# A change to a kernel

A Trainium2 kernel in raw Bass. Each change is traced through the code before it is run; then its result is given, and at the end why.

## The inputs

From the reference program:

~~~python
D_MODEL = 1024
BATCH = 1
SEQ = 512
DEPTH = 2
CONF_WIDTH = 512
CONF_KERNEL = 31
SC_WIDTH = 512
SC_KERNEL = 3
MLA_HEADS = 8
QK_NOPE = 64
QK_ROPE = 32
V_HEAD = 64
Q_LORA = 384
KV_LORA = 256
MLA_WIDTH = MLA_HEADS * V_HEAD
ROPE_THETA = 10000.0
Q_BLOCK = 128
N_BRANCH = 3
LN_EPS = 1e-5
RMS_EPS = 1e-6
DEEPNORM_ALPHA = (2 * DEPTH) ** 0.25
DEEPNORM_BETA = (8 * DEPTH) ** -0.25
ADA_SCALE = 0.5
IN_SIZES = (2 * CONF_WIDTH, CONF_WIDTH, 3 * SC_WIDTH, SC_WIDTH, Q_LORA, KV_LORA, QK_ROPE, MLA_WIDTH, N_BRANCH * D_MODEL)
D_IN = 2 * CONF_WIDTH + CONF_WIDTH + 3 * SC_WIDTH + SC_WIDTH + Q_LORA + KV_LORA + QK_ROPE + MLA_WIDTH + N_BRANCH * D_MODEL
CTX_LEN = 256
GRID_W = 64
N_MIXERS = 2
EXPAND = 2
D_INNER = EXPAND * D_MODEL
MLSTM_HEADS = 4
MLSTM_HEAD_DIM = D_INNER // MLSTM_HEADS
CHUNK = 64
CONV_K = 3
FOURIER_GROUPS = 8
FOURIER_GROUP_DIM = D_INNER // FOURIER_GROUPS
N_MLSTM_LAYERS = (DEPTH + 1) // 2
N_FOURIER_LAYERS = DEPTH // 2
EPS = 1e-6
H = MLSTM_HEADS
def setup_inputs(seed=0):
    out = dict(first_inputs(seed))
    for name, value in second_inputs(seed + 1).items():
        if name != "x":
            out[name + "_2"] = value
    return out
def setup_inputs(seed=0):
    import zlib
    import numpy as np
    out = dict(_drawn_inputs(seed))
    spreads = {}
    factors = {'b_ada': 8.0,
     'conv_a_w': 2.808,
     'conv_a_b': 8.0,
     'ln_a_g': 8.0,
     'ln_a_b': 8.0,
     'q_norm_g': 8.0,
     'kv_norm_g': 8.0,
     'w_uq': 8.0,
     'w_ukv': 4.372,
     'w_c_out': 4.558,
     'm_conv_b_2': 3.446,
     'm_b_i_2': 8.0}
    for name, (base, spread) in spreads.items():
        noise = np.random.default_rng([zlib.crc32(name.encode()), seed]).standard_normal(out[name].shape)
        drawn = base * np.exp(spread * noise) if base else spread * noise
        out[name] = __import__('jax').numpy.asarray(drawn.astype(out[name].dtype))
    for name, factor in factors.items():
        out[name] = (out[name] * factor).astype(out[name].dtype)
    return out
~~~

## The kernel

This version passes the check below. Parts that the changes do not touch are left out, as marked.

~~~python
from contextlib import ExitStack
import numpy as np
import concourse.bass as bass
from concourse import mybir
F32 = mybir.dt.float32
F32R = mybir.dt.float32r
I32 = mybir.dt.int32
ACT = mybir.ActivationFunctionType
ALU = mybir.AluOpType
AX = mybir.AxisListType.X
D = 1024
KT = D // 128
S = 512
L1 = 2
# ... lines 15 to 19 left out
ALPHA = (2 * L1) ** 0.25
# ... lines 21 to 44 left out
BASE_A = L1 * PER_LAYER
# ... lines 46 to 52 left out
for _l in range(L1):
# ... lines 54 to 80 left out
def program(nc, io, known):
    ctx = ExitStack()
    with ctx:
# ... lines 84 to 91 left out
        R_H, R_U, R_W = 0, 16 * KB, 48 * KB
# ... lines 93 to 96 left out
        uH, uL = at(R_U, [128, KT, S], F32R), at(R_U + 16 * KB, [128, KT, S], F32R)
# ... lines 98 to 123 left out
        tmp = [at(R_T + T * i, [128, S]) for i in range(5)]
# ... lines 125 to 156 left out
        banks = [ctx.enter_context(nc.psum_tensor(f"bank{i}", [128, 512], F32)) for i in range(8)]
        x_park = nc.dram_tensor("x_park", [KT, 128, S], F32, kind="Internal").ap()
        pe_done, act_done, dve_done = sem("pe_done"), sem("act_done"), sem("dve_done")
# ... lines 160 to 272 left out
        P, A, Dn = cp.when, ca.when, cd.when
# ... lines 274 to 302 left out
        ADA_ORDER = [list(dict.fromkeys(stream_tile(l, g, which, tile) for which, g, tile, _, _ in ADA_PRODUCTS[l])) for l in range(L1)]
        ADA_TILE = [[ADA_ORDER[l].index(stream_tile(l, g, which, tile)) for which, g, tile, _, _ in ADA_PRODUCTS[l]] for l in range(L1)]
        ADA_DONE = [[max(m for m, t in enumerate(tiles) if t == k) for k in range(len(order))] for tiles, order in zip(ADA_TILE, ADA_ORDER)]
        ADA_BEFORE = (0, len(ADA_ORDER[0]))
        UKV_BLOCKS = [B_UKV(l) + k for l in range(L1) for k in range(2)]
        def by_head(raw): return raw[:].rearrange("p (h t c) -> p h t c", h=HEADS, t=2)
        @block.sync
        def _(sp):
# ... lines 311 to 358 left out
            for l in range(L1):
# ... lines 360 to 377 left out
        def _(pool):
# ... lines 379 to 409 left out
            for l in range(L1):
# ... lines 411 to 440 left out
        def _(act):
# ... lines 442 to 516 left out
            for l in range(L1):
# ... lines 518 to 620 left out
                def units(step, middle):
                    if step == 0:
                        middle()
# ... lines 624 to 630 left out
                    middle()
# ... lines 632 to 727 left out
                for q in range(4):
                    for n in range(6 if q else 0):
                        merge_gate(2 * q + n // 3, n % 3)
                        if l == L1 - 1 and q == 1:
# ... lines 732 to 742 left out
                for j in range(KT):
# ... lines 744 to 749 left out
                    if l < L1 - 1:
# ... lines 751 to 762 left out
                if l < L1 - 1:
# ... lines 764 to 769 left out
                if l == L1 - 1:
# ... lines 771 to 774 left out
            for j in range(KT):
                act.wait_ge(dve_done, Dn(L1 - 1, "x_norm", j))
                if j >= 3:
                    act.wait_ge(pe_done, P("n0", "sq", j - 3))
                act.activation(sq_t[j % 3][:], x[:, j, :], ACT.Square, bias=V("ln_b", L1 - 1, j)).then_inc(act_done, a("n0", "sq", j))
            norm_std(S, KT, ("n0",), bank=5)
            split_to(AB["gates", 0] + 1 + RING)
            for j in range(KT // 2):
                layer_out(L1 - 1, j)
            for j in range(KT):
                norm_high(uH, j, S, ada[:, 2, j:j + 1], ("n0",))
                if j + KT // 2 < KT:
                    layer_out(L1 - 1, j + KT // 2)
            def xm_out(h, c, middle=None):
# ... lines 789 to 801 left out
                if middle:
                    middle()
# ... lines 804 to 1110 left out
        def _(dve):
# ... lines 1112 to 1172 left out
            def scaled_vectors():
                for l in range(L1):
# ... lines 1175 to 1204 left out
            def first_low(j):
# ... lines 1206 to 1211 left out
                low(uL[:, j, :], tmp[U_TMP[j % 3]][:], uH[:, j, :], 0, "uL", j)
# ... lines 1213 to 1229 left out
            def norm_recip(cols, label, tmp=tmp):
                wa(*label, "std")
                if cols == S:
                    dve.reciprocal(tmp[2][:, 0:S // 4], tmp[2][:, 0:S // 4]).then_inc(dve_done, d(*label, "rstd"))
                    wp(*label, "spread")
# ... lines 1235 to 1237 left out
            def norm_parts(tiles, hi, lo, js, cols, shift, label, tmp=tmp, ready=None, rstd=None):
                def low_part(j):
                    wa(*label, "uH", j)
                    dve.scalar_tensor_tensor(lo[:, j, :], tmp[3 + j % 2][:, 0:cols], shift(j), hi[:, j, :].bitcast(F32),
                                             ALU.add, ALU.subtract).then_inc(dve_done, d(*label, "uL", j))
                for j in js:
                    if j >= 2:
                        wd(*label, "uL", j - 2)
# ... lines 1246 to 1292 left out
            for l in range(L1):
# ... lines 1294 to 1303 left out
                for j in range(KT + 1 if l else 0):
                    if j < KT:
                        if j >= 3:
                            wd(l, "uL", j - 3)
                        dve.scalar_tensor_tensor(tmp[U_TMP[j % 3]][:], x[:, j, :], scale1[:, 0, j:j + 1], banks[6][:], ALU.mult, ALU.mult)\
                            .then_inc(dve_done, d(l, "u", j))
                    if j:
                        wa(l, "uH", j - 1)
                        dve.scalar_tensor_tensor(uL[:, j - 1, :], tmp[U_TMP[(j - 1) % 3]][:], scale1[:, 1, j - 1:j], uH[:, j - 1, :].bitcast(F32),
                                                 ALU.add, ALU.subtract).then_inc(dve_done, d(l, "uL", j - 1))
# ... lines 1314 to 1319 left out
                wp(l, "q", "spread")
# ... lines 1321 to 1398 left out
                def units(step, middle):
                    if step == 0:
                        middle()
# ... lines 1402 to 1408 left out
                    middle()
# ... lines 1410 to 1474 left out
                wp(l, "a", "spread")
# ... lines 1476 to 1516 left out
                if l + 1 < L1:
# ... lines 1518 to 1521 left out
                for j in range(KT):
# ... lines 1523 to 1531 left out
                    if l == L1 - 1 and j == 4:
                        norm_scales(3, 0)
                        norm_recip(CTX, ("nc",), ctx_tmp)
                    if l == L1 - 1 and j == 1:
                        clear_gates()
                    if l == L1 - 1 and j in (5, 6):
# ... lines 1538 to 1542 left out
                if l == L1 - 1:
# ... lines 1544 to 1546 left out
                if l == L1 - 1:
                    frames()
                wp(l, "x", "spread")
            for j in range(KT):
                x_norm(L1 - 1, j)
# ... lines 1552 to 1554 left out
            norm_parts(x, uH, uL, range(KT), S, lambda j: ada[:, 2, j:j + 1], ("n0",), ready=lambda j: (L1 - 1, "y", j), rstd=banks[5])
# ... lines 1556 to 1809 left out
            norm_parts(x, uH, uL, range(KT), S, lambda j: ada[:, 4, j:j + 1], ("n1",), rstd=banks[3])
# ... lines 1811 to 1877 left out
        def _(pe):
# ... lines 1879 to 1885 left out
            def chunk(out, tiles, label, ends=(), middle=None):
                for n, (b, s, xh, xl) in enumerate(tiles):
                    if n == len(tiles) // 2 and middle:
                        middle()
# ... lines 1890 to 1892 left out
                    mm = product(out, wh, wl, xh, xl, n == 0, n == len(tiles) - 1)
                    if b in ends and n + 1 < len(tiles) and tiles[n + 1][0] != b:
                        mm.then_inc(pe_done, p("block", b))
                mm.then_inc(pe_done, p(*label))
                if tiles[-1][0] in ends:
                    cp.also("block", tiles[-1][0])
                for b in ends:
                    if b in [PER_LAYER * l + ADA_FOLD for l in range(L1)]:
                        fold_quarters(b // PER_LAYER)
            def u_chunk(bank, b, label, middle=None):
                chunk(bank[:], [(b, k, uH[:, k, :], uL[:, k, :]) for k in range(KT)], label, (b,), middle)
            def key_rope_chunk(l, middle):
                b = B_KR(l)
                pe.wait_ge(weights_lo, b + 1)
                for k in range(KT):
                    if k == KT // 2 and middle:
                        middle()
                    both = hi_of(b)[:, k * 128:(k + 1) * 128]
                    pe.matmul(banks[7][:], both, uH[:, k, :], start=(k == 0), stop=False)
                    mm = pe.matmul(banks[7][:], both, uL[:, k, :], start=False, stop=(k == KT - 1))
                mm.then_inc(pe_done, p(l, "k_rope"))
                cp.also("block", b)
            def first_chunks(out, b, labels, ready, xh=uH, xl=uL):
                for k in range(KT):
                    pe.wait_ge(dve_done, ready(k))
                    for n, bank in enumerate(out):
                        if k == 0:
                            pe.wait_ge(weights_lo, b + n + 1)
                        wh, wl = w_at(b + n, k)
                        mm = product(bank[:], wh, wl, xh[:, k, :], xl[:, k, :], k == 0, k == KT - 1)
                        if k == KT - 1:
                            mm.then_inc(pe_done, p(*labels[n]))
                            cp.also("block", b + n)
            def first_four(banks, labels):
                def step(k, n):
                    pe.wait_ge(dve_done, Dn(0, "uL", k))
                    if k == 0:
                        pe.wait_ge(weights_lo, n + 1)
                    mm = product(banks[n][:], *w_at(n, k), uH[:, k, :], uL[:, k, :], k == 0, k == KT - 1)
                    if k == KT - 1:
                        mm.then_inc(pe_done, p(*labels[n]))
                        cp.also("block", n)
                def steps(*pairs):
                    for k, n in pairs:
                        step(k, n)
                stay_busy(14)
                first_rows_of(0)
                stay_busy(2)
                first_columns(0)
                stay_busy(8)
                steps((0, 0), (0, 1), (1, 0), (1, 1))
                first_rows_of(1)
                steps((0, 2))
                first_columns(1)
                steps((1, 2), (2, 0), (2, 1), (2, 2), (3, 0), (3, 1), (3, 2))
                first_rows_of(2)
                steps((0, 3))
                first_columns(2)
                steps((1, 3), (2, 3), (3, 3), *((4, n) for n in range(4)), (5, 0))
                first_rows_of(3)
                steps((5, 1))
                first_columns(3)
                steps((5, 2), (5, 3), *((k, n) for k in (6, 7) for n in range(4)))
            def fold_quarters(l):
                pe.wait_ge(dve_done, Dn("ada_quarters", l))
                n = 16 * (11, 13)[l]
                pe.matmul(banks[7][:, 0:n], fold[:], ada_quarters[:, 0:n], start=True, stop=True).then_inc(ada_taken, 1)
            def sum_rows(bank, tile, n, j, label):
                pe.matmul(bank[:], ones[:], tile, start=(j == 0), stop=(j == n - 1)).then_inc(pe_done, p(*label))
            def sum_quarters(bank, tile, first, last, label):
                for j in range(4):
                    mm = pe.matmul(bank[32 * j:32 * j + 32, 0:128], ones[:, 0:32], tile[:, 128 * j:128 * (j + 1)], start=first, stop=last)
                mm.then_inc(pe_done, p(*label))
            def spread(bank, quarters, label):
                pe.wait_ge(dve_done, Dn(*label, "rstd"))
                for j in range(4):
                    row = ident[:, 32 * j:32 * j + 1].to_broadcast([128, 32])
                    for m in range(4):
                        mm = pe.matmul(bank[32 * m:32 * (m + 1), 128 * j:128 * (j + 1)], row, quarters[:, 0:128], start=True, stop=True)
                mm.then_inc(pe_done, p(*label, "spread"))
# ... lines 1973 to 1985 stand in the diff
                    pe.wait_ge(act_done, A(*label, "sq", j))
                    if tmp is sq_t:
                        sum_quarters(banks[bank], sq_t[j % 3], j == 0, j == KT - 1, (*label, "sq", j))
                        continue
                    tile = tmp[j % 2]
                    pe.matmul(banks[bank][:, 0:cols], ones[:], tile[:, 0:cols], start=(j == 0), stop=(j == KT - 1))\
                        .then_inc(pe_done, p(*label, "sq", j))
            def sums_of_two(label, total, square):
                pe.wait_ge(dve_done, Dn(*label, "added", KT - 2))
                sum_quarters(banks[3], total, True, False, (*label, "sq_first"))
                pe.wait_ge(act_done, A(*label, "sq", KT - 1))
                sum_quarters(banks[3], square, False, True, (*label, "sq", KT - 1))
            def first_rows_of(g):
                if g:
                    pe.wait_ge(dve_done, Dn("first_out", g - 1))
                for k in range(KT):
                    if k % 4 == 0:
                        pe.wait_ge(shift_landed[g][k // 4], 16)
                        pe.wait_ge(scale_landed[g][k // 4], 16)
                    for j in range(4):
                        tile = ada_first[g][(SHIFT, SCALE)[j // 2]][k // 4][:, k % 4, 128 * (j % 2):128 * (j % 2 + 1)]
                        mm = pe.matmul(banks[7][32 * j:32 * j + 32, 0:128], c_act[:, k, 0:1].to_broadcast([128, 32]), tile,
                                       start=(k == 0), stop=(k == KT - 1))
                mm.then_inc(pe_done, p("first_rows", g))
            def first_columns(g):
                if g == 0:
                    pe.wait_ge(ident_landed, 16)
                pe.wait_ge(dve_done, Dn("first_rows", g))
                pe.transpose(banks[7][:, 128:256], first_rows[g][:], ident[:]).then_inc(pe_done, p("first_columns", g))
            def stay_busy(n):
                for _ in range(n):
                    pe.matmul(banks[5][:, 0:128], ones[:], ones[:], start=True, stop=True)
            pe.wait_ge(dve_done, Dn("c_act"))
            for l in range(L1):
                if l:
                    keep_busy(5, 1)
                    spread(banks[6], tmp[2], (l - 1, "x"))
                    keep_busy(5, 2)
                turn = lambda: spread(banks[2], tmp[2], (l, "q"))
                if l:
                    first_chunks(banks[0:2], B_QL(l), [(l, "q_lat", j) for j in range(2)], lambda k: Dn(l, "uL", k))
                    u_chunk(banks[4], B_QL(l) + 2, (l, "q_lat", 2))
                    u_chunk(banks[3], B_KVL(l), (l, "kv_lat", 0))
                else:
                    first_four([banks[0], banks[1], banks[4], banks[3]], [*((l, "q_lat", j) for j in range(3)), (l, "kv_lat", 0)])
                    u_chunk(banks[6], B_KVL(l) + 1, (l, "kv_lat", 1))
                for j in range(3):
                    pe.wait_ge(act_done, A(l, "q_lat_sq", j))
                    sum_quarters(banks[2], tmp[U_TMP[j]], j == 0, j == 2, (l, "q_sq", j))
                if l:
                    u_chunk(banks[6], B_KVL(l) + 1, (l, "kv_lat", 1), turn)
                key_rope_chunk(l, None if l else turn)
                pe.wait_ge(act_done, A(l, "q_std"))
                for j in range(2):
                    pe.wait_ge(act_done, A(l, "kv_lat_sq", j))
                    if j == 0:
                        pe.wait_ge(dve_done, Dn(l, "qn", 2))
                    sum_rows(banks[2], tmp[j % 2][:], 2, j, (l, "kv_sq", j))
                for k in range(3):
                    pe.wait_ge(dve_done, Dn(l, "qnL", k))
                    if k == 0:
                        pe.wait_ge(weights_lo, B_UQ(l) + 1)
                    mm = product(banks[Q_BANK[0]][:], *w_at(B_UQ(l), k), qnH[:, k, :], qnL[:, k, :], k == 0, k == 2)
                mm.then_inc(pe_done, p(l, "q", 0))
                for h in range(1, HEADS):
                    if h >= 4:
                        pe.wait_ge(act_done, A(l, "q", h - 4))
                        pe.wait_ge(dve_done, Dn(l, "q_pe", h - 4))
                    tiles = [(B_UQ(l) + (3 * h + k) // 8, (3 * h + k) % 8, qnH[:, k, :], qnL[:, k, :]) for k in range(3)]
                    ends = [B_UQ(l) + i for i in range(3) if 3 * h <= 8 * i + 7 < 3 * h + 3]
                    chunk(banks[Q_BANK[h % 4]][:], tiles, (l, "q", h), ends)
                pe.wait_ge(dve_done, Dn(l, "knL", 1))
                b = B_UKV(l)
                for n in range(HEADS // 2):
                    if n == 0:
                        pe.wait_ge(dve_done, Dn(l, "k_rope"))
                    if n >= 2:
                        pe.wait_ge(act_done, A(l, "k", 2 * n - 3))
                    chunk(banks[KV_BANK[n % 2]][:], [(b + k, n, knH[:, k, :], knL[:, k, :]) for k in range(2)], (l, "k", n))
                for t in range(4):
# ... lines 2066 to 2106 left out
                def units(step, middle):
                    if step == 0:
                        middle()
# ... lines 2110 to 2113 left out
                    middle()
# ... lines 2115 to 2125 left out
                    units(2 * j, mid)
                    def mid(j=j):
                        pe.wait_ge(dve_done, Dn(l, "a", j - 1) if j else Dn(l, "q_pe", 7))
                        u_chunk(banks[1], B_A(l) + 2 * j + 1, (l, "a1", j))
                    units(2 * j + 1, mid)
                for j in range(NA):
                    for k, name in enumerate(("xb", "gc", "gb", "bg")):
                        def mid(j=j, k=k, name=name):
                            if name == "xb":
                                if j:
                                    pe.wait_ge(dve_done, Dn(l, "bc", j - 1))
                                else:
                                    pe.wait_ge(act_done, A(l, "a2", NA - 1))
                            if name == "gc":
                                pe.wait_ge(dve_done, Dn(l, "bsilu", j - 1) if j else Dn(l, "a", NA - 1))
                            if name == "gb":
                                pe.wait_ge(act_done, A(l, "xb", j))
                            if name == "bg":
                                pe.wait_ge(dve_done, Dn(l, "bp", j))
                            u_chunk(banks[k % 2], B_B(l) + 4 * j + k, (l, name, j))
                        units(8 + 4 * j + k, mid)
                for j in range(NA):
                    def mid(j=j):
                        if j >= 2:
                            pe.wait_ge(dve_done, Dn(l, "ag", j - 2))
                        else:
                            pe.wait_ge(dve_done, Dn(l, ("bc", "bsilu")[j], NA - 1))
                        u_chunk(banks[j % 2], B_AG(l) + j, (l, "ag", j))
                    units(24 + j, mid)
                for j in range(NA):
                    def mid(j=j):
                        pe.wait_ge(dve_done, Dn(l, "csilu", j - 2) if j >= 2 else Dn(l, "ag", 2 + j))
                        u_chunk(banks[j % 2], B_CG(l) + j, (l, "cg", j))
                    units(28 + j, mid)
                def merge(jj, k, middle=None):
                    n = 3 * jj + k
                    b = B_Y(l) + 9 * (jj // 2) + 3 * (jj % 2) + k
                    pe.wait_ge(*((act_done, A(l, "mg", *divmod(n - 2, 3))) if n >= 2 else (dve_done, Dn(l, "csilu", 2 + n))))
                    u_chunk(banks[n % 2], b, (l, "mg", jj, k), middle)
                for j in range(NA):
                    if j == 2:
                        turn_unit(31)
                    pe.wait_ge(dve_done, Dn(l, "tap", j, TAPS_A - 1))
                    sum_rows(banks[7], a_acc[:, j, :], NA, j, (l, "a_mean_", j))
                cp.also(l, "a_mean")
                pv_pair(15)
                merge(0, 0)
                for j in range(NA):
                    pe.wait_ge(act_done, A(l, "a_sq", j))
                    if j == 0:
                        pe.wait_ge(act_done, A(l, "exp", 30))
                    sum_quarters(banks[3], a_sq_t[j], j == 0, j == NA - 1, (l, "a_sq", j))
                merge(0, 1, lambda: spread(banks[3], tmp[2], (l, "a")))
                for q in range(4):
                    for c in range(2):
                        for k in range(3):
                            if q or c or k > 1:
                                merge(2 * q + c, k)
                    for c in range(2):
                        jj = 2 * q + c
                        for k in range(3):
                            n = 3 * jj + k
                            if n == 0:
                                pe.wait_ge(dve_done, Dn(l, "aL", NA - 1))
                                pe.wait_ge(dve_done, Dn(l, "a_cent", NA - 1))
                                pe.wait_ge(act_done, A(l, "a_std"))
                                pe.wait_ge(act_done, A(l, "probs_t", 31))
                                pe.wait_ge(act_done, A(l, "o", 15))
                            if n >= 5:
                                pe.wait_ge(dve_done, Dn(l, "gy", *divmod(n - 5, 3)))
                            b, half = B_Y(l) + 9 * q + 6 + (3 * c + k) // 2, (3 * c + k) % 2
                            xh, xl = ((aH, aL), (bH, bL), (cH, cL))[k]
                            chunk(banks[2 + n % 5][:], [(b, 4 * half + i, xh[:, i, :], xl[:, i, :]) for i in range(NA)],
                                  (l, "yb", jj, k), (b,) if half else ())
                pe.wait_ge(act_done, A(l, "mg", KT - 1, 2))
                first_chunks(banks[0:2], B_O(l), [(l, "wo", j) for j in range(2)], lambda k: Dn(l, "mL", k), mH, mL)
                for j in range(2, KT):
                    pe.wait_ge(dve_done, Dn(l, "r", j - 2))
                    chunk(banks[j % 2][:], [(B_O(l) + j, k, mH[:, k, :], mL[:, k, :]) for k in range(KT)], (l, "wo", j), (B_O(l) + j,))
                    if l == L1 - 1 and 2 <= j <= 4:
# ... lines 2206 to 2213 stand in the diff
            def pair(b, slots, lat, con, bank_pair, label, free, end, middle=None):
                latents, context = bank_pair
                for f in free:
                    pe.wait_ge(*f)
                pe.wait_ge(weights_lo, b + 1)
                for n, s in enumerate(slots):
                    if n == len(slots) // 2 and middle:
                        middle()
                    wh, wl = w_at(b, s)
                    first, last = n == 0, n == len(slots) - 1
                    product(banks[latents][:], wh, wl, *lat(n), first, last)
                    mm = product(banks[context][:, 0:CTX], wh, wl, *con(n), first, last)
                mm.then_inc(pe_done, p(*label))
                if end:
                    cp.also("block", b)
            def gate(kt, lat, con, label, free):
                for f in free:
                    pe.wait_ge(*f)
                h, last = label[1], label == ("gate_k", MH - 1, NC - 1)
                w = gate_w[h % 2][:, kt, :]
                for n in range(2):
                    pe.matmul(banks[7][0:GATE_ROWS, :], w, lat[n], start=False, stop=(last and n == 1))
                    mm = pe.matmul(banks[6][0:GATE_ROWS, 0:CTX], w, con[n], start=False, stop=(last and n == 1))
                mm.then_inc(pe_done, p(*label))
            def start_gates():
                pe.wait_ge(dve_done, Dn("gate_zero"))
                pe.wait_ge(dve_done, Dn(L1 - 1, "x_norm", KT - 1))
                pe.matmul(banks[7][:], gate_zero[:], vec[0:32, 0:512], start=True, stop=False)
                pe.matmul(banks[6][:, 0:CTX], gate_zero[:], vec[0:32, 0:CTX], start=True, stop=False)
            def xm(h, c, middle=None):
                if h == 0:
                    free = [(act_done, A("xm", 0, 0))] if c == 3 else []
                elif h == 1 and c < 3:
                    free = [(act_done, A("xm", *((0, 2), (0, 1), (1, 0))[c]))]
                elif c == 0:
                    free = [(act_done, A("xm", h - 1, 3))]
                elif c == 1 and h > 1:
                    free = [(dve_done, Dn("qcL", h - 1, 2))]
                elif c == 3 and h == 1:
                    free = [(dve_done, Dn("qcL", 0, 2))]
                else:
                    free = [(act_done, A("xm", h, c - 1))]
                pair(AB["x", h, c], range(KT), lambda k: (uH[:, k, :], uL[:, k, :]), lambda k: (cH2[:, k, :], cL2[:, k, :]),
                     X_BANK(h, c), ("xm", h, c), free, True, middle)
            def gate_x(h, c):
                pe.wait_ge(act_done, A("xm", h, c))
                if c == 0:
                    pe.wait_ge(dve_done, Dn("gate_w", h))
                for bank, first, n in ((banks[7], CTX, S // 2), (banks[6], 0, CTX // 2)):
                    for half in range(2):
                        part = xm_f[c % 2][:, first + n * half:first + n * (half + 1)]
                        for k in range(2):
                            row = 64 * half + 32 * k
                            mm = pe.matmul(bank[row:row + 8, n * half:n * (half + 1)], gate_v[h % 2][:, c, 8 * k:8 * k + 8], part, start=False, stop=False)
                mm.then_inc(pe_done, p("gate_x", h, c))
            def gates_of_two(h, c):
                gate_x(h, c)
                gate_x(h, c + 1)
            def gate_q(h, e):
                gate(GQ + e, (qH[:, e, :], qL[:, e, :]), (qcH[:], qcL[:]), ("gate_q", h, e), [(dve_done, Dn("qcL", h, e))])
            def gate_k(h, e):
                gate(GK + e, (kH[:, e, CTX:], kL[:, e, CTX:]), (kH[:, e, 0:CTX], kL[:, e, 0:CTX]), ("gate_k", h, e),
                     [(dve_done, Dn("kL", h, e, 1))])
            def projected(name, h, e, free):
                xcl = lambda k: (xcH[:, k, CTX:], xcL[:, k, CTX:])
# ... lines 2279 to 2286 stand in the diff
            keep_busy(7, 1)
            start_gates()
            for k in range(KT):
                pe.wait_ge(dve_done, Dn("n0", "uL", k))
                for c in range(2):
                    mm = product(banks[c][:], *w_at(AB["x", 0, c], k), uH[:, k, :], uL[:, k, :], k == 0, k == KT - 1)
                    if k == KT - 1:
                        mm.then_inc(pe_done, p("xm", 0, c))
                        cp.also("block", AB["x", 0, c])
            for c in (2, 3):
                xm(0, c, None if c == 3 else lambda: gates_of_two(0, 0))
            for h in range(MH):
                more = h + 1 < MH
                if more:
                    xm(h + 1, 0, lambda: gates_of_two(h, 2))
                    if h == 0:
                        xm(1, 1)
                        xm(1, 2, lambda: gates_of_two(1, 0))
                else:
                    gates_of_two(h, 2)
                b = AB["q", h, 0]
                for k in range(NC):
                    pe.wait_ge(*((xc_low, NC * h + k if h else k + 1) if h or k < 3 else (dve_done, Dn("last_low"))))
                    for e in range(3 if h else 2):
                        if k == 0:
                            pe.wait_ge(weights_lo, b + e // 2 + 1)
                            if e == 0:
                                pe.wait_ge(act_done, A("s", h - 1, 3) if h else A("xm", 0, 3))
                            elif e == 1:
                                pe.wait_ge(act_done, A("s", h - 1, 2) if h else A("xm", 1, 1))
                            else:
                                pe.wait_ge(act_done, A("xm", h + 1, 0) if more else A("xm", h, 3))
                        latents, context = QUERY_BANK[e]
                        w = w_at(b + e // 2, 4 * (e % 2) + k)
                        product(banks[latents][:], *w, xcH[:, k, CTX:], xcL[:, k, CTX:], k == 0, k == NC - 1)
                        mm = product(banks[context][:, 0:CTX], *w, xcH[:, k, 0:CTX], xcL[:, k, 0:CTX], k == 0, k == NC - 1)
                        if k == NC - 1:
                            mm.then_inc(pe_done, p("q", h, e))
                            if e == 1:
                                cp.also("block", b)
                if h == 0:
                    projected("q", 0, 2, [(act_done, A("xm", 1, 2))])
                gate_q(h, 0)
                gate_q(h, 1)
                projected("q", h, 3, [(dve_done, Dn("qcL", h, 0))])
                gate_q(h, 2)
                if more and h:
                    xm(h + 1, 1)
                for e in range(NC):
                    projected("k", h, e, [(dve_done, (Dn("qcL", h, 1), Dn("qcL", h, 3), Dn("kL", h, 0, 1), Dn("kL", h, 1, 1))[e])])
                    if e == 0:
                        gate_q(h, NC - 1)
                    else:
                        gate_k(h, e - 1)
                if more:
                    xm(h + 1, 2 if h else 3, (lambda: gates_of_two(h + 1, 0)) if h else None)
                gate_k(h, NC - 1)
                for i in range(4):
                    latents, context = S_BANK[i % 2]
                    if i >= 2:
                        pe.wait_ge(act_done, A("s", h, i - 2))
                    for k in range(NC):
                        qh, ql = qH[:, k, 128 * i:128 * (i + 1)], qL[:, k, 128 * i:128 * (i + 1)]
                        product(banks[latents][:], qh, ql, kH[:, k, CTX:], kL[:, k, CTX:], k == 0, k == NC - 1)
                        mm = product(banks[context][:, 0:CTX], qh, ql, kH[:, k, 0:CTX], kL[:, k, 0:CTX], k == 0, k == NC - 1)
                    mm.then_inc(pe_done, p("scores", h, i))
                    if more and h and i == 0:
                        xm(h + 1, 3)
            def o_chunk(h, i):
                if h or i:
                    pe.wait_ge(*((act_done, A("o", h, i - 1)) if i else (dve_done, Dn("x2", h - 1, 4))))
                else:
                    pe.wait_ge(act_done, A("s", MH - 1, 3))
                u_chunk(banks[0], B_Z(h) + 2 * i, ("o", h, i))
            def z_chunk(h, i):
                if h or i:
                    pe.wait_ge(dve_done, Dn("z_gate", h, i - 1) if i else Dn("x2", h - 1, 5))
                u_chunk(banks[1], B_Z(h) + 2 * i + 1, ("z", h, i))
            o_chunk(0, 0)
            pe.wait_ge(dve_done, Dn("g_G"))
# ... lines 2367 to 2461 left out
            spread(banks[3], tmp[2], ("n1",))
# ... lines 2463 to 2498 left out
            first_chunks(banks[0:2], B_FU(0), [("fu", 0, c) for c in range(2)], lambda k: Dn("n1", "uL", k))
# ... lines 2500 to 2530 left out
            spread(banks[3], f_rstd, ("nf",))
# ... lines 2532 to 2574 left out
def vectors_of(g):
# ... lines 2576 to 2581 left out
    for l in range(L1):
# ... lines 2583 to 2658 left out
def layout(inputs):
    g = {k: np.asarray(v) for k, v in inputs.items()}
    vectors = vectors_of(g)
    blocks = [b for l in range(L1) for b in layer_blocks(g, l)]
# ... lines 2663 to 2691 left out
~~~

## The check

Each version is built for the chip and then run in the instruction-level simulator with its race detector on. The run must end, and the outputs must be finite and agree with the reference within bounds. A version can fail by a data race, a semaphore race, a deadlock, NaN or inf, wrong values, a read of memory that it has not written, or a refusal by the build. The simulator fills memory that was never written with NaN and refuses most reads of bytes that still belong to an earlier tile.

## Change 1, to the kernel above

~~~diff
--- before.py
+++ after.py
@@ -1973,13 +1973,11 @@
             def keep_busy(bank, n):
                 for _ in range(n):
                     pe.matmul(banks[bank][:], ones[:], vec[:, 0:512], start=True, stop=True)
-            def context_tile(c, middle=None):
+            def context_tile(c, ks):
                 b = AB["x", 0, c]
-                pe.wait_ge(dve_done, Dn("nc", "uL", KT - 1))
                 pe.wait_ge(weights_lo, b + 1)
-                for k in range(KT):
-                    if k == KT // 2 and middle:
-                        middle()
+                for k in ks:
+                    pe.wait_ge(dve_done, Dn("nc", "uL", k))
                     product(banks[2 + c][:, 0:CTX], *w_at(b, k), cH2[:, k, :], cL2[:, k, :], k == 0, k == KT - 1)
             def norm_sums(js, cols, label, tmp=tmp, bank=3):
                 for j in js:
@@ -2206,8 +2204,12 @@
                         norm_sums(range(3 * j - 6, min(3 * j - 3, KT)), CTX, ("nc",), ctx_tmp, 4)
                 pe.wait_ge(dve_done, Dn(l, "r_sum", KT - 2))
                 sum_rows(banks[6], tmp[3][:], 2, 0, (l, "x_mean_first"))
+                if l == L1 - 1:
+                    context_tile(0, range(2))
                 pe.wait_ge(dve_done, Dn(l, "r", KT - 1))
                 sum_rows(banks[6], x[:, KT - 1, :], 2, 1, (l, "x_mean"))
+                if l == L1 - 1:
+                    context_tile(0, range(2, 5))
                 for j in range(KT):
                     pe.wait_ge(act_done, A(l, "x_sq", j))
                     sum_quarters(banks[3], sq_t[j % 3], j == 0, j == KT - 1, (l, "x_sq", j))
@@ -2279,8 +2281,10 @@
                 xcc = lambda k: (xcH[:, k, 0:CTX], xcL[:, k, 0:CTX])
                 pair(AB[name, h, e // 2], [4 * (e % 2) + k for k in range(NC)], xcl, xcc, QUERY_BANK[e] if name == "q" else KEY_BANK[e % 2],
                      (name, h, e), free, e % 2 == 1)
-            context_tile(0, lambda: spread(banks[6], tmp[2], (L1 - 1, "x")))
-            context_tile(1)
+            context_tile(0, range(5, 6))
+            spread(banks[6], tmp[2], (L1 - 1, "x"))
+            context_tile(0, range(6, KT))
+            context_tile(1, range(KT))
             norm_sums(range(KT), S, ("n0",), sq_t, 5)
             keep_busy(7, 1)
             spread(banks[5], tmp[2], ("n0",))
~~~

### Trace

1. The diff, hunk by hunk.
- Hunk 1: `context_tile(c, middle)` becomes `context_tile(c, ks)`. The wait on `Dn("nc", "uL", KT - 1)` becomes one wait per k, and the `middle` hook goes. It touches `banks[2 + c][:, 0:CTX]`, `cH2`, `cL2`, `dve_done` and `weights_lo`.
- Hunk 2: in the last layer, k = 0, 1 of tile 0 go between `x_mean_first` and `x_mean`, and k = 2, 3, 4 between `x_mean` and the `x_sq` sums. Bank 2 is written there; banks 6 and 3 are the neighbours.
- Hunk 3: k = 5, then the spread of x into bank 6, then k = 6, 7, then tile 1 in bank 3.

2. Coverage of k. Tile 0 gets range(2) = 0, 1; range(2, 5) = 2, 3, 4; range(5, 6) = 5; range(6, 8) = 6, 7. Each k appears once, in ascending order. `start` is `k == 0`, met only in the first piece, and `stop` is `k == KT - 1`, met only in the last. Tile 1 gets range(8). Both sums therefore have all eight terms.

3. Does splitting tile 0's group let another group clear its bits? Between the pieces PE issues `sum_rows(banks[6], ...)`, `sum_quarters(banks[3], ...)` and `spread(banks[6], ...)`. The Trainium skill's PSUM page says that a first matmul clears `has_written` only in the 2 KiB bank holding its output, over the quadrants written. Banks 3 and 6 are not bank 2, so its bits survive. TensorE matmuls complete in program order, so the pieces also add up in order.

4. Is bank 2 free at the new, earlier place? Its previous writers in this layer are the `yb` chunks, `banks[2 + n % 5]` with n = 3*jj + k: n = 0, 5, 10, 15, 20. The last, n = 20, is jj = 6, k = 2, and its evacuation carries the name `gy` 6, 2. The explicit wait `Dn(l, "gy", *divmod(n - 5, 3))` reaches only n = 18 at n = 23, so it does not cover n = 20. Afterwards, however, `first_chunks(banks[0:2], B_O(l), ..., lambda k: Dn(l, "mL", k), mH, mL)` waits at k = 7 for the low half of merged tile 7. That tile sums the three branches of jj = 7, whose gy products follow those of jj = 6 on the in-order Vector queue, and `dve_done` is one running count. The bank 2 reads are behind PE before any `wo` result exists.

5. Who else might use bank 2 between `wo` and the new matmuls? `wo` uses `banks[j % 2]`, 0 and 1. The context norm sums use bank 4 (`norm_sums(..., CTX, ("nc",), ctx_tmp, 4)`). x mean uses 6 and x squares use 3. Earlier users of bank 2 (among them `q_sq`, `kv_sq` and the q spread) precede the `yb` chunks that step 4 covers. The printed lines show no reader on ACT or DVE at that point; most of lines 744 to 774 and 1523 to 1546 are left out.

6. Bank 3 for tile 1: its `start` at k = 0 would destroy the `x_sq` sum if ACT had not read it. In the new order `spread(banks[6], tmp[2], (L1 - 1, "x"))` comes before `context_tile(1, ...)`, and the spread begins with `pe.wait_ge(dve_done, Dn(*label, "rstd"))`. The reciprocal follows `wa(l, "x_std")`, which is the ACT read of bank 3. That order is kept, since no tile 1 matmul was moved ahead of the spread.

7. Does the removed wait leave an operand unprotected? The old wait for k = 7 covered all k. The new one, `pe.wait_ge(dve_done, Dn("nc", "uL", k))`, sits before each product. In `norm_parts`, `low_part(j)` does `wa(*label, "uH", j)` before writing `lo[:, j, :]` and increments `d(*label, "uL", j)` on that instruction. Reaching the count thus means that both `cH2[:, k, :]` and `cL2[:, k, :]` for this k are written. Each k has its own label, so the names exist. Later tiles may still be under way in other columns, which PE does not read.

8. Bank 6: the mean is an accumulation of two, start at `x_mean_first` and stop at `x_mean`. The inserted products between them go to bank 2, so the mean group stays open undisturbed. The order of x_mean, DVE's use of it, and the spread overwriting bank 6 after `rstd` is unchanged.

9. Could PE now wait for something that needs PE? First point: after `x_mean_first`, PE waits for nc uL 0 and 1 before `x_mean`. DVE needs the nc scale for these. Its recip runs at `j == 4` of the last-layer loop, and its sums were issued by PE at j = 2, 3, 4 (0..2, 3..5, 6..7), before. The loop then has special work at `if l == L1 - 1 and j in (5, 6)`, whose body is left out; its position fits the first nc parts, emitted before `r` 7. If uL 0 or 1 were emitted after a DVE wait on `x_mean`, there would be a cycle; no printed line says so.

10. Second point: k = 2, 3, 4 are awaited after `x_mean` but before the `x_sq` sums. A cycle needs those parts on DVE or ACT to stand behind something built on the sums, such as the x reciprocal. The last-layer block at 1544 to 1546 is left out. What is printed is that the old code needed uL 7 before the spread, so all nc parts precede DVE's `wp(l, "x", "spread")`. ACT squares rotate over three `sq_t` tiles, so ACT may stall at x_sq 3 until PE consumes tile 0. An nc uH queued behind that stall would also close a cycle, yet the order on ACT is unprinted. This remains the main open risk.

11. Third point: k = 5 before the spread is weaker than the old demand for k = 7 there, so it adds no wait. Moving k = 6, 7 after it only loosens.

12. Weights: `weights_lo >= b + 1` for `AB["x", 0, 0]` is now needed before the x squares. The slot depends on blocks PE has already finished, the last being `B_O(l) + 6` with `wo` 6. The splitting places on ACT and the other engines are left out, so whether the split stands ahead of x's statistics cannot be read; the same kind of cycle is the only danger. The block's release remains `cp.also("block", AB["x", 0, c])` in the n0 loop, after the last use, so the ring cannot overwrite it between pieces.

13. Operands: both context operands are the existing float32r tiles, and the output is 256 fp32 columns of one bank. Nothing new is illegal, and no tile or semaphore is added.

14. Weighing: the sums, bits, banks and per-k waits close. The riskiest new access is the early write of bank 2, closed by `lambda k: Dn(l, "mL", k)`. What is left is a possible cycle through unprinted DVE, ACT or split order. The 2, 3, 1, 2 division of k agrees with nc work at j = 5 and 6 but does not prove it. The forecast is a pass, with deadlock as the likeliest failure.

Verdict before the run: it passes the check (chance of passing: 77 in 100).

### Result

The version passed the check.

## Why change 1 passed

A near version deadlocked:

~~~text
DeadlockException: Deadlock detected!
simulate(): machine quiescent with 32 timeline(s) still parked — deadlock:
  core 0 I-1032: parked on SemWait { wait: SyncWait { sync_type: semaphore, id: 103, ant_name: Some("weights_hi"), wait_mode: sem_ge_imm, wait_value: Some(91), wait_reg: None }, receive_overhead_ns: 35 }
  core 0 I-12736: parked on SemWait { wait: SyncWait { sync_type: semaphore, id: 104, ant_name: Some("weights_lo"), wait_mode: sem_ge_imm, wait_value: Some(176), wait_reg: None }, receive_overhead_ns: 12 }
[cut]
~~~

From that version to this one:

~~~diff
--- before.py
+++ after.py
@@ -2205,8 +2205,10 @@
                 pe.wait_ge(dve_done, Dn(l, "r_sum", KT - 2))
                 sum_rows(banks[6], tmp[3][:], 2, 0, (l, "x_mean_first"))
-                context_tile(0, range(2))
+                if l == L1 - 1:
+                    context_tile(0, range(2))
                 pe.wait_ge(dve_done, Dn(l, "r", KT - 1))
                 sum_rows(banks[6], x[:, KT - 1, :], 2, 1, (l, "x_mean"))
-                context_tile(0, range(2, 5))
+                if l == L1 - 1:
+                    context_tile(0, range(2, 5))
                 for j in range(KT):
                     pe.wait_ge(act_done, A(l, "x_sq", j))
~~~

The place most easily broken is the guard `if l == L1 - 1:` around the two new calls. They stand inside `for l in range(L1):`, and `L1` is 2, so without it they run in layer 0 too.

`context_tile` waits `pe.wait_ge(weights_lo, b + 1)` with `b = AB["x", 0, c]`, a block after both layers (`BASE_A = L1 * PER_LAYER` suggests this; the table is left out). In layer 0 that block cannot arrive: blocks are released by later matmuls, through `cp.also("block", b)`, and PE stands in front of them. The near version's message fits: one instruction is parked on `weights_lo` 176, another on `weights_hi` 91. That the first is PE in layer 0 and the second a stage of the weight stream is likely; the message names no engine. Its wait for `Dn("nc", "uL", k)` would also be too early in layer 0.

With the guard, the two new calls run only in the last layer, after `wo`. Together with the calls after the loop, the k ranges 0-1, 2-4, 5, 6-7 cover all eight once, in bank 2, and each k waits for its own `uL`.

The deciding rule comes from the code: a wait on an in-order queue must not need what that queue does later. The run shows the last-layer order of ACT and DVE allows it.

On a chip. No chip run of this version is shown, and a pass in the simulator leaves that open.

The trace in hindsight. The forecast was right. Nothing decided it outright: step 1 recorded "in the last layer", but no step tested what the guard prevents, and the closing step named the early write of bank 2 as riskiest. Step 12 came nearest, with the `weights_lo` wait, yet looked only at the last layer. Steps 2, 3 and 7 close coverage, bits and operands; recounted, the `yb` chunks in bank 2 are n = 0, 5, 10, 15, 20, and the waits reach n = 18. Step 4's order of the `gy` products before `mL`, step 12's "blocks PE has already finished", and steps 9 and 10 rest on left-out lines. The pass settles the cycles doubted in 9, 10 and 12 for the simulator.

To carry over. When a matmul with a wait on streamed weights is moved up into a per-layer loop, check which trips reach it and whether that block can have arrived on each of them, since blocks ahead of it are released by the same queue.
